# A change to a kernel

A Trainium2 kernel in raw Bass. Each change is traced through the code before it is run; then its result is given, and at the end why.

## The inputs

From the reference program:

~~~python
D_MODEL = 1024
BATCH = 1
SEQ = 256
DEPTH = 1
GRID_W = 64
CTX_LEN = 256
HEAD_DIM = 64
ROPE_THETA = 10000.0
NORM_EPS = 1e-6
Q_BLOCK = 128
DIFF_HEADS = 4
DIFF_V_DIM = 2 * HEAD_DIM
DIFF_WIDTH = DIFF_HEADS * DIFF_V_DIM
GQA_Q_HEADS = 8
GQA_KV_HEADS = 2
GQA_GROUP = GQA_Q_HEADS // GQA_KV_HEADS
GQA_WIDTH = GQA_Q_HEADS * HEAD_DIM
MIX_WIDTH = DIFF_WIDTH + GQA_WIDTH
GQA_KV_WIDTH = GQA_KV_HEADS * HEAD_DIM
IN_COLS = 3 * DIFF_WIDTH + GQA_WIDTH + 2 * GQA_KV_WIDTH
_IN_SPLITS = (DIFF_WIDTH, 2 * DIFF_WIDTH, 3 * DIFF_WIDTH,
              3 * DIFF_WIDTH + GQA_WIDTH, 3 * DIFF_WIDTH + GQA_WIDTH + GQA_KV_WIDTH)
PEER_HEADS = 8
PEER_N_KEYS = 128
PEER_N_EXPERTS = PEER_N_KEYS * PEER_N_KEYS
PEER_QUERY_DIM = 256
PEER_HALF = PEER_QUERY_DIM // 2
PEER_TOPK = 16
PEER_CHUNK = 128
DEPTH_2 = 2
MIX_WIDTH_2 = D_MODEL
FOURIER_WIDTH = MIX_WIDTH_2 // 2
N_HEADS = (MIX_WIDTH_2 - FOURIER_WIDTH) // HEAD_DIM
N_KV_HEADS = 2
KV_GROUP = N_HEADS // N_KV_HEADS
BLOCK = 128
def setup_inputs(seed=0):
    out = dict(first_inputs(seed))
    for name, value in second_inputs(seed + 1).items():
        if name != "x":
            out[name + "_2"] = value
    return out
def setup_inputs(seed=0):
    import zlib
    import numpy as np
    out = dict(_drawn_inputs(seed))
    spreads = {}
    factors = {'norm1_g': 8.0,
     'norm2_g': 8.0,
     'diff_lq1': 8.0,
     'diff_lq2': 3.224,
     'diff_subln_g': 7.713,
     'gqa_q_norm_g': 8.0,
     'gqa_k_norm_g': 8.0,
     'peer_wq': 3.511,
     'peer_subkeys': 3.488,
     'peer_u': 3.946,
     'peer_v': 3.521,
     'norm1_2': 3.694,
     'b_fourier_2': 3.774,
     'q_norm_2': 8.0,
     'k_norm_2': 8.0,
     'sink_2': 8.0,
     'g_fourier_out_2': 6.167,
     'g_attn_out_2': 5.327,
     'norm2_2': 5.524,
     'conv_b_2': 5.462}
    for name, (base, spread) in spreads.items():
        noise = np.random.default_rng([zlib.crc32(name.encode()), seed]).standard_normal(out[name].shape)
        drawn = base * np.exp(spread * noise) if base else spread * noise
        out[name] = __import__('jax').numpy.asarray(drawn.astype(out[name].dtype))
    for name, factor in factors.items():
        out[name] = (out[name] * factor).astype(out[name].dtype)
    return out
~~~

## The kernel

This version passes the check below. Parts that the changes do not touch are left out, as marked.

~~~python
from contextlib import ExitStack
import numpy as np
import concourse.bass as bass
from concourse import mybir
F32 = mybir.dt.float32
F32R = mybir.dt.float32r
U32 = mybir.dt.uint32
ALU = mybir.AluOpType
ACT = mybir.ActivationFunctionType
AX = mybir.AxisListType
P = 128
D = 1024
S = 256
NC = S // P
KD = D // P
EPS = 1e-6
HD = 64
# ... lines 18 to 23 left out
NKEY = 128
LAYERS = 2
FF = 2816
FT = FF // P
FW = 512
NEG = -3.0e38
# ... lines 30 to 39 left out
IN_PIECES = (4, 2, 4, 4, 4)
IP = sum(IN_PIECES)
def in_end(b):
# ... lines 43 to 49 stand in the diff
PIECE = 1024
PIECES = 3
SPLIT = [(0, 4), (1, 2), (2, 4), (5, 4), (6, 4)] + [(7 + j, 4) for j in range(UP)] \
    + [(7 + UP + j, min(4, FT - 4 * j)) for j in range(DOWN)]
# ... lines 54 to 59 left out
P_O, P_UP, P_DOWN = slot_end(2), slot_end(6), slot_end(6 + UP)
assert slot_end(5) == P_O + 6
assert PL % PIECES == 0
S_NORM1, S_NORM2 = 0, 8
S_TILES = 16
MIX_TILES = ((0, 0, 0), (0, 1, 5), (1, 0, 2), (1, 1, 5))
NS = 16
GROUP = 4
GROUPS = TOPK // GROUP
STAGES = NC * PH
# ... lines 70 to 76 stand in the diff
    for name, w in widths.items():
        out[name] = (at, w)
        at += w
    return out, at
CO, CW = offsets(CONST)
LO, LW = offsets(LPAR)
# ... lines 83 to 86 left out
TB = 4
# ... lines 88 to 90 left out
class Chain:
    def __init__(self, eng, sem, passed):
        self.eng, self.sem, self.passed, self.base, self.n = eng, sem, passed, 0, 0
    def run(self, ins, settle=False):
        ins.then_inc(self.sem, 1)
        self.n += 1
        self.eng.wait_ge(self.sem, self.base + self.n)
        if settle:
            self.eng.sem_inc(self.passed, 1)
# ... lines 100 to 105 left out
def program(nc, x, ctx, const, lpar, b1w, wq, sk, uv, lw, out):
    with ExitStack() as stack:
        def sb(name, shape, dt=F32):
            return stack.enter_context(nc.sbuf_tensor(name, shape, dt))
        def sem(name):
            return stack.enter_context(nc.semaphore(name))
        ring = sb("ring", [P, RING, SLOT])
        with nc.sbuf_tensor("arena", [P, 82 * 256], F32) as arena, nc.sbuf_tensor("hT", [P, KD, S], F32) as hT, \
                nc.sbuf_tensor("skb", [P, 2 * PH * NKEY], F32) as skb, nc.sbuf_tensor("wqb", [P, KD, 256], F32) as wqb:
            pass
        arena_r = sb("arena_r", [P, 82 * 256], F32R)
        hH = sb("hH", [P, KD, S], F32R)
# ... lines 118 to 120 left out
        xr = sb("xr", [P, NC, D])
        cst = sb("cst", [P, CW])
        lps = sb("lps", [P, LAYERS, LW])
        lp = sb("lp", [P, LW])
# ... lines 125 to 130 left out
        ps = stack.enter_context(nc.psum_tensor("ps", [P, 8, 512], F32))
# ... lines 132 to 139 left out
        def con(name):
            at, w = CO[name]
            return cst[:, at:at + w]
        def lpv(name):
            at, w = LO[name]
            return lp[:, at:at + w]
        ident = con("ident")
        small_at = [0]
        def small(*shape):
            n = int(np.prod(shape))
            a = sm[:, small_at[0]:small_at[0] + n]
            small_at[0] += n
            return a.rearrange("p (a b) -> p a b", a=shape[0]) if len(shape) == 2 else a
# ... lines 153 to 194 left out
        g2b = wqb[:, 0:4, :].rearrange("p a b -> p (a b)")
# ... lines 196 to 198 left out
        urow = area(8, NC, FW)
        qraw2 = area(12, NC, 512)
        kraw2 = area(16, NC, 128)
        qrow2 = area(17, NC, 512)
        krow2 = area(21, NC, 128)
        vrow2 = area(22, NC, 128)
# ... lines 205 to 216 left out
        hL = area(44, KD, S, of=arena_r)
# ... lines 218 to 228 left out
        modc = small(48, 2)
        scA = small(8, 2)
        sc2 = small(8)
        ss = small(32)
        mean = small(32)
        inv = small(32)
        root = small(32)
        tmp = small(32)
        rstd = small(32)
        lam = small(4)
        nmx = small(2, 2)
# ... lines 240 to 245 stand in the diff
        prob = sb("prob", [P, 2, TOPK])
        dots = sb("dots", [P, 2, TOPK])
# ... lines 248 to 261 left out
        const_in, const2_in, x_in, ctx_in, lpar_in, sk_in, wq_in = (sem(n) for n in (
            "const_in", "const2_in", "x_in", "ctx_in", "lpar_in", "sk_in", "wq_in"))
        slot_in = [sem(f"slot_in{i}") for i in range(RING)]
        act_step, dve_step, passed, pool_passed = sem("act_step"), sem("dve_step"), sem("passed"), sem("pool_passed")
        fills = sem("fills")
# ... lines 267 to 269 left out
        sq_done, var_ready, root_done = sem("sq_done"), sem("var_ready"), sem("root_done")
# ... lines 271 to 289 left out
        pair_free = sem("pair_free")
        dots_ready, gelu_done, w_ready = sem("dots_ready"), sem("gelu_done"), sem("w_ready")
# ... lines 292 to 297 stand in the diff
        act_prod, act_hi = sem("act_prod"), sem("act_hi")
        l_sc, l_masked, l_mx, l_exp, l_pt, l_pto, l_pv, l_pvo = (sem(n) for n in (
            "l_sc", "l_masked", "l_mx", "l_exp", "l_pt", "l_pto", "l_pv", "l_pvo"))
        yt_done, yt_out = sem("yt_done"), sem("yt_out")
        l_yf, l_yfo, l_fo, l_oo, l_x = (sem(n) for n in ("l_yf", "l_yfo", "l_fo", "l_oo", "l_x"))
        up_mid, up_conv, silu_done, act_ready = (sem(n) for n in ("up_mid", "up_conv", "silu_done", "act_ready"))
        dn_out, l_par, out_done = sem("dn_out"), sem("l_par"), sem("out_done")
        block = stack.enter_context(nc.Block())
        def slot(n):
            return ring[:, n % RING, :].rearrange("p (k n) -> p k n", k=KD)
# ... lines 308 to 318 left out
        def transposes(pe, g0, tiles, off=0):
# ... lines 320 to 325 left out
        def leave(eng, ops, g0, parity, off=0):
# ... lines 327 to 357 left out
        def first_high(act, *pieces):
            for p in pieces:
# ... lines 360 to 363 left out
                nc.scalar.activation(wHa[p % PIECES], first_raw(p), ACT.Copy).then_inc(a_hi, 1)
# ... lines 365 to 371 left out
        def mod_high(act, *pieces):
            for p in pieces:
# ... lines 374 to 379 left out
                nc.scalar.activation(wHm[p % PIECES], mod_raw(p), ACT.Copy).then_inc(m_hi, 1)
# ... lines 381 to 387 left out
        def row_tiles(rows, n=NC):
# ... lines 389 to 395 left out
        def in_high(act, *pieces):
            for p in pieces:
# ... lines 398 to 402 left out
                nc.scalar.activation(in_buffers(p)[0][p % PIECES], in_raw(p), ACT.Copy).then_inc(in_hi, 1)
        def in_rest(dve, *pieces):
            for p in pieces:
                dve.wait_ge(in_hi, p + 1)
                high, low = in_buffers(p)
# ... lines 408 to 414 left out
        def out_high(act, *pieces):
            for p in pieces:
# ... lines 417 to 420 left out
                nc.scalar.activation(wHo[p % PIECES], out_raw(p), ACT.Copy).then_inc(wo_hi, 1)
# ... lines 422 to 436 left out
        def weight_high(act, l, *pieces):
            for p in pieces:
                j, q = PIECE_AT[p]
                if q == 0:
                    wait_lslot(act, l, j)
                if p >= PIECES:
                    act.wait_ge(piece_used, l * PL + p - PIECES + 1)
                if P_O <= p < P_UP:
                    for kk in range(2):
                        cols_, k = slice(kk * 512, (kk + 1) * 512), 2 * q + kk
                        last = nc.scalar.activation(wH[p % PIECES][:, cols_], piece_raw(p)[:, cols_], ACT.Copy,
                                                    scale=lpv("gmix")[:, k:k + 1])
                    last.then_inc(w_hi, 1)
                    continue
                nc.scalar.activation(wH[p % PIECES], piece_raw(p), ACT.Copy).then_inc(w_hi, 1)
        def weight_rest(dve, l, *pieces):
            for p in pieces:
                dve.wait_ge(w_hi, l * PL + p + 1)
                if P_O <= p < P_UP:
                    for kk in range(2):
                        cols_, k = slice(kk * 512, (kk + 1) * 512), 2 * PIECE_AT[p][1] + kk
                        last = nc.vector.scalar_tensor_tensor(wL[p % PIECES][:, cols_], piece_raw(p)[:, cols_],
                                                              lpv("gmix")[:, k:k + 1],
                                                              wH[p % PIECES][:, cols_].bitcast(F32),
                                                              ALU.mult, ALU.subtract)
                    last.then_inc(w_lo, 1)
# ... lines 463 to 476 stand in the diff
            return dst[:, 4 * half:4 * half + 4, c * P:(c + 1) * P], ps[:, bank, :].rearrange("p (k n) -> p k n", k=4)
        def mix_high(act, l, i):
            dst, src = mix_part(mixH, i)
            act.wait_ge(mix_tile, l * 4 + i + 1)
            nc.scalar.activation(dst, src, ACT.Copy).then_inc(mix_hi, 1)
# ... lines 482 to 487 left out
        def act_pt(act, m):
# ... lines 489 to 491 left out
            nc.scalar.activation(PT[:, m % 2, 0, :], ps[:, 4, :], ACT.Copy).then_inc(pt_act, 1)
        def heads_norm1(dve, V, run, variance, newton, rotate, cos1, sin1, rt, piece):
            dve.wait_ge(sq_done, 2)
# ... lines 495 to 513 left out
        def _(sp):
            head = CO["lam"][0]
            sp.dma_start(cst[:, 0:head], const[:, 0:head]).then_inc(const_in, 16)
            def b1_used(n):
                if n < MOD_A:
                    sp.wait_ge(a_raw, n + 1)
                    sp.wait_ge(a_lo, 2 * (n + 1))
                elif n < MOD_A + IN1:
                    sp.wait_ge(in_lo, in_end(n - MOD_A))
                elif n < OUT_AT:
                    sp.wait_ge(m_lo, 4 * (n - MOD_A - IN1 + 1))
                else:
                    sp.wait_ge(wo_lo, 4 * (n - OUT_AT + 1))
            def l_used(l, j):
                if j == 3:
                    sp.wait_ge(yt_done, l * 4 + 4)
                elif j == 4:
                    sp.wait_ge(l_yf, l * 2 + 2)
                else:
                    sp.wait_ge(w_lo, l * PL + slot_end(j))
            def load_layer(l, j):
# ... lines 535 to 538 left out
                sp.dma_start(ring[:, n % RING, 0:w], src).then_inc(slot_in[n % RING], 16)
            for n in range(B1_SLOTS):
# ... lines 541 to 543 left out
                sp.dma_start(ring[:, n % RING, 0:w], b1w[n, :, 0:w]).then_inc(slot_in[n % RING], 16)
                if n == 1:
                    sp.dma_start(ctxr, ctx.rearrange("(c p) d -> p c d", p=P)).then_inc(ctx_in, 16)
                    sp.dma_start(xr[:, :, :], x.rearrange("(c p) d -> p c d", p=P)).then_inc(x_in, 16)
                if n == MOD_A + 1:
                    sp.dma_start(cst[:, head:CW], const[:, head:CW]).then_inc(const2_in, 16)
            sp.dma_start(lps[:, :, :], lpar.rearrange("l p n -> p l n")).then_inc(lpar_in, 16)
            sp.wait_ge(modcol_done, MOD_A + MOD_B)
            sp.dma_start(wqb[:, :, :], wq[0, :, :].rearrange("p (k n) -> p k n", k=KD)).then_inc(wq_in, 16)
            sp.wait_ge(in_used, IP)
            sp.dma_start(skb[:, :], sk).then_inc(sk_in, 16)
            with sp.Fori(1, PH) as h:
                sp.wait_ge(q_done, h)
                sp.dma_start(wqb[:, :, :], wq[bass.ds(h, 1), :, :].rearrange("a p (k n) -> (a p) k n", k=KD))\
                    .then_inc(wq_in, 16)
            sp.wait_ge(pair_in[NS - 1], 16 * STAGES)
            for j in range(RING):
                sp.wait_ge(pair_free, NS + TOPK * (STAGES - 1) + 2 * j + 2)
                load_layer(0, j)
            with sp.Fori(0, LAYERS - 1) as l:
# ... lines 564 to 566 left out
                for j in range(RING):
                    l_used(l, LSLOTS - RING + j)
                    load_layer(l + 1, j)
# ... lines 570 to 576 stand in the diff
        def _(pool):
            nc.gpsimd.memset(sil2[:, :, 2:4], 0.0).then_inc(fills, 1)
            nc.gpsimd.memset(zero, 0.0).then_inc(fills, 1)
            nc.gpsimd.memset(ones, 1.0).then_inc(fills, 1)
            def gather(n, c, k):
                pool.wait_ge(pair_free, TOPK * n + k + 1)
                pool.sem_inc(pool_passed, 1)
                pool.indirect_dma_start(pairs_at[k], None, uv,
                                        bass.IndirectOffsetOnAxis(ap=ids[:, c, k:k + 1], axis=0))\
                    .then_inc(pair_in[k], 16)
            def stage(n, c):
                pool.wait_ge(ids_ready, n + 1)
                pool.sem_inc(pool_passed, 1)
# ... lines 590 to 593 left out
            pool.sem_inc(pool_passed, 1)
            for k in range(TOPK):
                if k == 4:
                    pool.wait_ge(mod_used, MOD_C)
                    pool.sem_inc(pool_passed, 1)
                gather(0, 0, k)
            stage(1, 1)
# ... lines 601 to 606 stand in the diff
            def mod_rows(i, bank):
                n = i + IN1 + OUT1
                wait_slot(pe, n)
                for k in range(KD):
                    last = nc.tensor.matmul(ps[0:2, bank, :], sil2[:, k, 0:2], slot(n)[:, k, :],
                                            start=(k == 0), stop=(k == KD - 1))
# ... lines 613 to 643 left out
            def norm1_tiles(*tiles):
                for k in tiles:
                    if k >= TB:
                        pe.wait_ge(n1_lo, k - TB + 1)
# ... lines 648 to 650 left out
            pe.wait_ge(fills, 1)
# ... lines 652 to 667 left out
            for p, (b, q) in enumerate(IN_AT):
# ... lines 669 to 682 left out
                for j in IN_CHUNKS[b]:
                    dst = ps[:, IN_BANK[b] + j, 0:w]
                    for kk in range(kp):
                        k, cols_ = q * kp + kk, slice(kk * w, (kk + 1) * w)
                        high, low = whole_high[p % PIECES][:, cols_], whole_low[p % PIECES][:, cols_]
# ... lines 688 to 760 left out
            pe.wait_ge(fills, 3)
# ... lines 762 to 768 left out
            for k in range(KD):
                if k >= TB:
                    pe.wait_ge(o_lo, k - TB + 1)
# ... lines 772 to 799 left out
            def keys(h):
# ... lines 801 to 809 left out
                for c in range(NC):
                    for s in range(2):
                        at = (2 * c + s) * NKEY
# ... lines 813 to 856 left out
            with pe.Fori(0, LAYERS) as l:
# ... lines 858 to 860 left out
                    pe.wait_ge(tile_dve, off + (T_BASE + g) // 2)
                def group(bank, w, lhs, rhs, n):
# ... lines 863 to 876 stand in the diff
                    for dst, ah, al, cols_, first, end in triples:
                        nc.tensor.matmul(dst, ah, wH[p % PIECES][:, cols_], start=first, stop=False, skip_group_check=True)
# ... lines 879 to 882 left out
                def rows_by(p0, w, banks, high, rest, g0=None):
                    kp = PIECE // w
                    for q in range(KD // kp):
                        if g0 is not None:
                            pe.wait_ge(lo_out, l * S_TILES + g0 + (q + 1) * kp)
                        products(p0 + q, [
# ... lines 889 to 896 stand in the diff
                rows_by(6, 512, (4, 5), hH, hL)
                pe.wait_ge(lproj_out, l * 6 + 6)
                for f in range(4):
                    g = T_BASE + L_AT + f
                    tile_free(pe, g, off)
                    for c in range(NC):
                        last = nc.tensor.matmul(ps[:, g % TB, :], urow[:, c, f * P:(f + 1) * P],
                                                con("dfts")[:, c * 512:(c + 1) * 512], start=(c == 0), stop=(c == 1))
# ... lines 905 to 951 left out
                def turned(m):
# ... lines 953 to 955 left out
                    for g in range(2):
                        for kc in range(NC):
                            at = (2 * g + kc) * P
                            last = nc.tensor.transpose(ps[:, 6 + m % 2, at:at + P], E2[:, m % 2, at:at + P], ident)
                    last.then_inc(l_pt, 1)
                def mix_tiles(i):
# ... lines 962 to 970 left out
                    for k in range(4):
                        at = half * 512 + k * P
# ... lines 973 to 1004 left out
                mix_products(2)
                mix_products(3)
# ... lines 1007 to 1014 stand in the diff
                    for t in range(2):
                        p = P_UP + 2 * ft + t
                        pe.wait_ge(w_lo, l * PL + p + 1)
# ... lines 1018 to 1024 stand in the diff
                            last = nc.tensor.matmul(dst, wL[p % PIECES][:, k * P:(k + 1) * P], hH[:, k, :], start=False,
                                                    stop=(k == KD - 1))
                        last.then_inc(piece_used, 1)
                pe.wait_ge(l_oo, 4 * l + 4)
                for k in range(FT):
                    pe.wait_ge(act_ready, l * FT + k + 1)
# ... lines 1031 to 1037 stand in the diff
            act.wait_ge(const_in, 16)
            nc.scalar.activation(silu, con("c2").rearrange("p (k v) -> p k v", v=2), ACT.Exp, scale=-1.0)\
                .then_inc(silu_exp, 1)
            def table(func):
                chain.run(nc.scalar.activation(unused, con("ident")[:, 0:1], func))
            def squares(rows, acc, j0, n=NC, waste=junk):
                for j in range(n):
                    ins = nc.scalar.activation(waste, rows[:, j, :], ACT.Square, accum_out=acc[:, j0 + j:j0 + j + 1])
                    chain.run(ins)
            def roots(n, call):
                act.wait_ge(var_ready, call)
                nc.scalar.activation(root[:, 0:n], inv[:, 0:n], ACT.Sqrt).then_inc(root_done, 1)
            def mod_row_out(i, bank):
# ... lines 1051 to 1060 left out
                nc.scalar.activation(mod_row(i), ps[0:4 if mod_split(i) else 2, bank, :], ACT.Copy).then_inc(modrow_out, 1)
# ... lines 1062 to 1066 left out
            act.sem_inc(sq_done, 1)
# ... lines 1068 to 1084 left out
            def rows_out(b, j):
                src = ps[:, IN_BANK[b] + j, :]
                if b == 0:
                    nc.scalar.activation(krow[:, j, 0:512], src, ACT.Copy).then_inc(proj_act, 1)
                elif b == 1:
                    nc.scalar.activation(gkraw[:, j, :], src[:, 0:128], ACT.Copy)
                    nc.scalar.activation(vrow[:, j, 512:640], src[:, 128:256], ACT.Copy).then_inc(proj_act, 1)
                elif b == 2:
                    nc.scalar.activation(gqraw[:, j - 2, :], src, ACT.Copy).then_inc(proj_act, 1)
                else:
                    nc.scalar.activation(vrow[:, j, 0:512], src, ACT.Copy).then_inc(proj_act, 1)
# ... lines 1096 to 1107 left out
            nc.scalar.activation(sqq, gqraw, ACT.Square).then_inc(sq_done, 1)
# ... lines 1109 to 1137 left out
            nc.scalar.activation(E[:, 0, :, :], orow[:, :, 0:512], ACT.Square).then_inc(sq_done, 1)
# ... lines 1139 to 1152 left out
            act.sem_inc(sq_done, 1)
# ... lines 1154 to 1200 left out
            squares(xr, ss, 0, 1, waste=junk_h)
            act.sem_inc(sq_done, 1)
            roots(2, 5)
            with act.Fori(0, LAYERS) as l:
# ... lines 1205 to 1218 stand in the diff
                    act.wait_ge(piece_used, l * PL + slot_end(b))
# ... lines 1220 to 1231 stand in the diff
                        nc.scalar.activation(sqq2, qraw2, ACT.Square).then_inc(sq_done, 1)
                        weight_high(act, l, 8, 9)
                        roots(20, l * 4 + 7)
# ... lines 1235 to 1240 left out
                for m in range(8):
# ... lines 1242 to 1250 left out
                    if m < 4:
                        act.wait_ge(yt_done, l * 4 + m + 1)
                        nc.scalar.activation(yT[:, m, :], ps[:, 5, 0:S], ACT.Copy).then_inc(yt_out, 1)
# ... lines 1254 to 1258 left out
                    nc.scalar.activation(PT2[:, m % 2, :], ps[:, 6 + m % 2, :], ACT.Copy).then_inc(l_pto, 1)
# ... lines 1260 to 1268 left out
                mix_square(1, 1).then_inc(sq_done, 1)
# ... lines 1270 to 1275 left out
                act.sem_inc(sq_done, 1)
# ... lines 1277 to 1281 left out
                def gate(ft):
                    act.wait_ge(up_conv, l * 2 * FT + 2 * ft + 2)
                    if ft >= 2:
                        act.wait_ge(act_ready, l * FT + ft - 1)
                    nc.scalar.activation(sig[:, ft % 2, :], conv[:, ft % 2, 0, :], ACT.Silu).then_inc(silu_done, 1)
                def act_high(ft):
                    act.wait_ge(act_prod, l * FT + ft + 1)
                    nc.scalar.activation(actH[:, ft, :], sig[:, ft % 2, :], ACT.Copy).then_inc(act_hi, 1)
                for ft in range(FT):
                    for t in range(2):
                        p = P_UP + 2 * ft + t
                        act.wait_ge(piece_used, l * PL + p + 1)
                        if ft >= 2 and t == 0:
                            act.wait_ge(act_prod, l * FT + ft - 1)
# ... lines 1296 to 1309 left out
        def _(dve):
# ... lines 1311 to 1313 left out
            def variance(n, width):
                run(V.tensor_scalar(mean[:, 0:n], ss[:, 0:n], 1.0 / width, EPS, ALU.mult, ALU.add))
                V.reciprocal(inv[:, 0:n], mean[:, 0:n]).then_inc(var_ready, 1)
            def newton(n, call):
                dve.wait_ge(root_done, call)
                run(V.tensor_tensor(tmp[:, 0:n], root[:, 0:n], root[:, 0:n], ALU.mult))
                run(V.tensor_tensor(tmp[:, 0:n], tmp[:, 0:n], mean[:, 0:n], ALU.mult))
                run(V.tensor_scalar(tmp[:, 0:n], tmp[:, 0:n], -0.5, 1.5, ALU.mult, ALU.add))
                run(V.tensor_tensor(rstd[:, 0:n], root[:, 0:n], tmp[:, 0:n], ALU.mult))
# ... lines 1323 to 1343 left out
            dve.sem_inc(pair_free, NS)
# ... lines 1345 to 1355 left out
            dve.wait_ge(sq_done, 1)
# ... lines 1357 to 1374 left out
            V.tensor_tensor(scA, scA, con("n1g").unsqueeze(2).broadcast_to([P, 8, 2]), ALU.mult).then_inc(modA_ready, 1)
# ... lines 1376 to 1391 left out
            V.reduce_sum(lam[:, 2:4], hot[:, 0:128].rearrange("p (a b) -> p a b", a=2), axis=AX.X).then_inc(lam_sum, 1)
            cos1 = con("cos1").rearrange("p (c d) -> p c d", c=2)
            sin1 = con("sin1").rearrange("p (c d) -> p c d", c=2)
            rt = [xn1[:, 0, 0:512], xn1[:, 0, 512:1024]]
            dve.wait_ge(n1_done, KD)
            def rotated(b, j, count):
                dst = krow[:, j, 0:512] if b == 0 else qrow[:, j - 2, 0:512]
                rotate(dst, ps[:, IN_BANK[b] + j, :], cos1[:, j - 2, :], sin1[:, j - 2, :], 8, 2, rt).then_inc(proj_dve, 1)
# ... lines 1400 to 1411 left out
            dve.sem_inc(qk_ready, 1)
# ... lines 1413 to 1422 left out
            def attn_probs(m):
# ... lines 1424 to 1436 left out
                else:
                    dve.sem_inc(probs_ready, 1)
# ... lines 1439 to 1477 left out
            dve.wait_ge(sq_done, 3)
# ... lines 1479 to 1490 left out
            for k in range(KD):
                dve.wait_ge(o_hi, k + 1)
                src, high = ps[:, k % TB, 0:S], oH[:, k, :].bitcast(F32)
# ... lines 1494 to 1500 left out
            def square_of_chunk1():
                run(V.tensor_tensor_reduce(out=junk_v, in0=xr[:, 1, :], in1=xr[:, 1, :], scale=1.0, scalar=0.0,
                                           op0=ALU.mult, op1=ALU.add, accum_out=ss[:, 1:2]))
            def gated(row, banks, call0):
                for i, (c, n, bank) in enumerate(banks):
                    dst = xr[:, c, n * 512:(n + 1) * 512]
                    t = hot
                    run(V.tensor_tensor(t, ps[:, bank, :], row[:, n * 512:(n + 1) * 512], ALU.mult))
                    V.tensor_tensor(dst, dst, t, ALU.add).then_inc(wo_out, 1)
                    dve.wait_ge(wo_out, call0 + i + 1)
# ... lines 1511 to 1516 left out
            dve.wait_ge(sq_done, 4)
# ... lines 1518 to 1529 left out
            def topk(n, h, c):
                dve.wait_ge(s_done, h + 1)
                dve.sem_inc(passed, 1)
                for s in range(2):
                    top16(sval[:, s, :], sidx[:, s, :], ps[:, 1, (2 * c + s) * NKEY:(2 * c + s + 1) * NKEY])
                dve.sem_inc(topk_read, 1)
# ... lines 1536 to 1557 left out
            def products(n, c, ends=ENDS):
                for g, end in enumerate(ends):
                    start = ends[g - 1] if g else 0
                    for k in range(start, end):
                        dve.wait_ge(pair_in[k], 16 * n + 16)
                        V.tensor_tensor_reduce(out=urows[k], in0=urows[k], in1=hrow[:, c, :],
                                               scale=1.0, scalar=0.0, op0=ALU.mult, op1=ALU.add,
# ... lines 1565 to 1585 left out
            for k in range(8):
                last = V.tensor_scalar(diag2[:, k, :], ident, modc[:, 40 + k, 0:1], None, ALU.mult)
            last.then_inc(gd_ready, 1)
            products(STAGES - 1, 1, LAST_ENDS)
# ... lines 1590 to 1627 stand in the diff
                variance(20, HD)
                weight_rest(dve, l, P_O - 2, P_O - 1)
                newton(20, l * 4 + 7)
                for raw, r0, nh, gain in ((qraw2, 0, 16, "qn"), (kraw2, 16, 4, "kn")):
                    r3 = raw.rearrange("p c (h d) -> p (c h) d", d=HD)
                    run(V.tensor_tensor(r3, r3, rstd[:, r0:r0 + nh].unsqueeze(2).broadcast_to([P, nh, HD]), ALU.mult))
                    run(V.tensor_tensor(r3, r3, lpv(gain).unsqueeze(1).broadcast_to([P, nh, HD]), ALU.mult))
                for c in range(NC):
                    run(rotate(krow2[:, c, :], kraw2[:, c, :], cos2[:, c, :], sin2[:, c, :], 2, 1, rope_t2))
                    last = rotate(qrow2[:, c, :], qraw2[:, c, :], cos2[:, c, :], sin2[:, c, :], 8, 1, rope_t2)
# ... lines 1638 to 1649 left out
                def fourier_rows(c):
                    dve.wait_ge(l_yf, 2 * l + c + 1)
                    V.tensor_tensor(mixr[:, c, 0:512], ps[:, 5, :], lpv("bf"), ALU.add).then_inc(l_yfo, 1)
# ... lines 1653 to 1692 left out
                dve.wait_ge(sq_done, l * 4 + 8)
# ... lines 1694 to 1696 left out
                def mixed(half, n, bank):
                    dve.wait_ge(piece_used, l * PL + P_O + 4 * half + 2 * n + 2)
# ... lines 1699 to 1716 left out
                def gated_value(ft):
                    dve.wait_ge(silu_done, l * FT + ft + 1)
                    V.tensor_tensor(sig[:, ft % 2, :], sig[:, ft % 2, :], conv[:, ft % 2, 1, :], ALU.mult)\
                        .then_inc(act_prod, 1)
                def act_rest(ft):
                    dve.wait_ge(act_hi, l * FT + ft + 1)
                    V.tensor_tensor(actL[:, ft, :], sig[:, ft % 2, :], actH[:, ft, :].bitcast(F32), ALU.subtract)\
                        .then_inc(act_ready, 1)
                for ft in range(FT):
                    for t in range(2):
                        dve.wait_ge(up_mid, l * 2 * FT + 2 * ft + t + 1)
# ... lines 1728 to 1733 left out
                        weight_rest(dve, l, P_UP + 2 * ft + t + PIECES)
                    dve.wait_ge(up_conv, l * 2 * FT + 2 * ft + 2)
# ... lines 1736 to 1739 left out
                act_rest(FT - 2)
                gated_value(FT - 1)
                act_rest(FT - 1)
                weight_rest(dve, l, *range(P_DOWN + PIECES, PL))
                dve.wait_ge(piece_used, (l + 1) * PL)
# ... lines 1745 to 1752 stand in the diff
    if split:
        freq = (np.float32(theta) ** (-np.arange(half, dtype=np.float32) / np.float32(half))).astype(np.float32)
        row, col = np.arange(n) // 64, np.arange(n) % 64
# ... lines 1756 to 1759 left out
    cos = np.concatenate([np.concatenate([np.cos(a), np.cos(a)], 1) for a in ang], 1)
    sin = np.concatenate([np.concatenate([-np.sin(a), np.sin(a)], 1) for a in ang], 1)
# ... lines 1762 to 1766 left out
def kernel(**inp):
# ... lines 1768 to 1770 left out
    def chunks(m):
        return m.reshape(NC, P, -1).transpose(1, 0, 2).reshape(P, -1)
    def cols(vec):
        return vec.reshape(-1, P).T
    def rows(vec):
        return np.broadcast_to(vec.reshape(1, -1), (P, vec.size))
# ... lines 1777 to 1787 left out
    cos1, sin1 = table(S, HD // 2, 10000.0, True)
    cos2, sin2 = table(S, HD, 10000.0, False)
    q, k = np.arange(S)[:, None], np.arange(S)[None, :]
    mask = np.where(np.abs(q - k) <= 128, 0.0, NEG).astype(np.float32)
    cs, sn = dft(S, S ** -0.5)
    cd, sd = dft(FW, FW ** -0.5)
    const = dict(
        ident=np.eye(P, dtype=np.float32),
        c2=np.stack([cols(a["c"][0]), cols(a["c_ctx"])], axis=2).reshape(P, -1),
        bmod=cols(a["b_mod"][0]), n1g=cols(a["norm1_g"][0]), n2g=cols(a["norm2_g"][0]),
        subg=a["diff_subln_g"][0].reshape(P, 1),
        lam=rows(np.concatenate([a[n][0] for n in ("diff_lq1", "diff_lq2", "diff_lk1", "diff_lk2")])),
# ... lines 1800 to 1806 stand in the diff
    parts = dict(dq=win[:, 0:512], dk=win[:, 512:1024], dv=win[:, 1024:1536],
                 gq=swap_heads(win[:, 1536:2048], 1), kv=win[:, 2048:2304])
    wout = np.concatenate([wout[0:512], swap_heads(wout[512:1024], 0)], axis=0)
# ... lines 1810 to 1829 left out
        lw.append(np.stack([slot_of(m) for m in s]))
# ... lines 1831 to 1846 left out
~~~

## The check

Each version is built for the chip and then run in the instruction-level simulator with its race detector on. The run must end, and the outputs must be finite and agree with the reference within bounds. A version can fail by a data race, a semaphore race, a deadlock, NaN or inf, wrong values, a read of memory that it has not written, or a refusal by the build. The simulator fills memory that was never written with NaN and refuses most reads of bytes that still belong to an earlier tile.

## Change 1, to the kernel above

~~~diff
--- before.py
+++ after.py
@@ -43,7 +43,7 @@
     return sum(IN_PIECES[:b + 1])
 UP = FF // 256
 DOWN = (FT + 3) // 4
-LAYER_STEPS = 75 + 2 * FT
+LAYER_STEPS = 78 + 2 * FT
 LSLOTS = 3 + 1 + 1 + 2 + UP + DOWN
 assert LSLOTS % RING == 0
 HALF_SLOTS = (1, 4, LSLOTS - 1)
@@ -70,7 +70,7 @@
 ENDS = tuple(GROUP * (g + 1) for g in range(GROUPS))
 LAST_ENDS = (4, 8, 12, 14, 15, 16)
 CONST = dict(ident=128, c2=16, bmod=48, n1g=8, n2g=8, subg=1, sum4=2, lam=256, gqn=64, gkn=64,
-             cos1=128, sin1=128, cos2=128, sin2=128, iota=16, mask=512, dfts=1024, fg=1024)
+             cos1=128, sin1=128, cos2=128, sin2=128, iota=16, mask=512, dfts=1024, fg=1024, fgc=8)
 LPAR = dict(n1=8, n2=8, qn=64, kn=64, sink=8, gmix=8, bf=512, conv=FT * 8)
 def offsets(widths):
     out, at = {}, 0
@@ -240,6 +240,8 @@
         zs = small(2, 2)
         rz = small(2, 2)
         rzl = small(1)
+        rs1 = small(2)
+        pre = small(2)
         zk = small(2, 2)
         unused = small(1)
         best = sb("best", [P, 2, TOPK])
@@ -292,6 +294,7 @@
         diag_ready = sem("diag_ready")
         x_final = sem("x_final")
         l_rows, lproj_out, l_qk = (sem(n) for n in ("l_rows", "lproj_out", "l_qk"))
+        l_half, l_scale, l_unit = sem("l_half"), sem("l_scale"), sem("l_unit")
         w_hi, w_lo, piece_used = sem("w_hi"), sem("w_lo"), sem("piece_used")
         stile_done, hi_out, lo_out = sem("stile_done"), sem("hi_out"), sem("lo_out")
         mix_tile, mix_hi, mix_lo = sem("mix_tile"), sem("mix_hi"), sem("mix_lo")
@@ -463,14 +466,16 @@
                     continue
                 nc.vector.tensor_tensor(wL[p % PIECES], piece_raw(p), wH[p % PIECES].bitcast(F32), ALU.subtract)\
                     .then_inc(w_lo, 1)
-        def tiles_high(act, l, g0, dst, gain):
-            for k in range(KD):
+        def stile(g0, k):
+            return ps[:, (0, 1, 2, 3, 6, 7, 0, 1)[k] if g0 == S_NORM1 else k, 0:S]
+        def tiles_high(act, l, g0, dst, gain, tiles=range(KD)):
+            for k in tiles:
                 act.wait_ge(stile_done, l * S_TILES + g0 + k + 1)
-                nc.scalar.activation(dst[:, k, :], ps[:, k % TB, 0:S], ACT.Copy, scale=gain[:, k:k + 1]).then_inc(hi_out, 1)
-        def tiles_rest(dve, l, g0, dst, high, gain):
-            for k in range(KD):
+                nc.scalar.activation(dst[:, k, :], stile(g0, k), ACT.Copy, scale=gain[:, k:k + 1]).then_inc(hi_out, 1)
+        def tiles_rest(dve, l, g0, dst, high, gain, tiles=range(KD)):
+            for k in tiles:
                 dve.wait_ge(hi_out, l * S_TILES + g0 + k + 1)
-                nc.vector.scalar_tensor_tensor(dst[:, k, :], ps[:, k % TB, 0:S], gain[:, k:k + 1],
+                nc.vector.scalar_tensor_tensor(dst[:, k, :], stile(g0, k), gain[:, k:k + 1],
                                                high[:, k, :].bitcast(F32), ALU.mult, ALU.subtract).then_inc(lo_out, 1)
         def mix_part(dst, i):
             half, c, bank = MIX_TILES[i]
@@ -570,7 +575,7 @@
             for j in range(RING, LSLOTS):
                 l_used(LAYERS - 1, j - RING)
                 load_layer(LAYERS - 1, j)
-            sp.wait_ge(l_x, LAYERS + 1)
+            sp.wait_ge(dn_out, 4 * LAYERS)
             sp.dma_start(out.rearrange("(c p) d -> p c d", p=P), xr[:, :, :]).then_inc(out_done, 16)
             sp.wait_ge(out_done, 16)
         @block.gpsimd
@@ -601,6 +606,10 @@
             with pool.Fori(1, PH) as i:
                 stage(i * 2, 0)
                 stage(i * 2 + 1, 1)
+            pool.wait_ge(l_unit, 1)
+            pool.sem_inc(pool_passed, 1)
+            nc.gpsimd.memset(con("fg"), 1.0).then_inc(fills, 1)
+            nc.gpsimd.memset(pre, 1.0).then_inc(fills, 1)
         @block.tensor
         def _(pe):
             pe.wait_ge(const_in, 16)
@@ -863,14 +872,18 @@
                     for k in range(n):
                         last = nc.tensor.matmul(ps[:, bank, 0:w], lhs(k), rhs(k), start=(k == 0), stop=(k == n - 1))
                     return last
-                def split_tiles(g0, rows):
+                def split_tiles(rows):
                     for k in range(KD):
-                        g = g0 + k
-                        if g % KD >= TB:
-                            pe.wait_ge(lo_out, l * S_TILES + g - TB + 1)
                         for c in range(NC):
-                            last = nc.tensor.matmul(ps[:, k % TB, c * P:(c + 1) * P], rows[:, c, k * P:(k + 1) * P],
+                            last = nc.tensor.matmul(stile(S_NORM2, k)[:, c * P:(c + 1) * P], rows[:, c, k * P:(k + 1) * P],
                                                     scale_diag[:, c, :], start=True, stop=True)
+                        last.then_inc(stile_done, 1)
+                def raw_tiles(*tiles):
+                    for k in tiles:
+                        if k >= 6:
+                            pe.wait_ge(lo_out, l * S_TILES + S_NORM1 + k - 5)
+                        for c in range(NC):
+                            last = nc.tensor.transpose(stile(S_NORM1, k)[:, c * P:(c + 1) * P], xr[:, c, k * P:(k + 1) * P], ident)
                         last.then_inc(stile_done, 1)
                 def products(p, triples):
                     pe.wait_ge(w_lo, l * PL + p + 1)
@@ -889,8 +902,10 @@
                             (ps[:, banks[c], 0:w], high[:, q * kp + kk, c * P:(c + 1) * P],
                              rest[:, q * kp + kk, c * P:(c + 1) * P], slice(kk * w, (kk + 1) * w),
                              q + kk == 0, q * kp + kk == KD - 1) for c in range(NC) for kk in range(kp)])
-                pe.wait_ge(l_rows, 2 * l + 1)
-                split_tiles(S_NORM1, xr)
+                pe.wait_ge(l_half, 2 * l + 1)
+                raw_tiles(0, 1, 2, 3)
+                pe.wait_ge(l_half, 2 * l + 2)
+                raw_tiles(4, 5, 6, 7)
                 rows_by(0, 512, (4, 5), hH, hL, S_NORM1)
                 rows_by(4, 256, (6, 7), hH, hL)
                 pe.wait_ge(lproj_out, l * 6 + 2)
@@ -1007,8 +1022,8 @@
                 pe.wait_ge(mix_lo, l * 4 + 4)
                 for i in range(4, 8):
                     mix_products(i)
-                pe.wait_ge(l_rows, 2 * l + 2)
-                split_tiles(S_NORM2, xr)
+                pe.wait_ge(l_rows, l + 1)
+                split_tiles(xr)
                 for ft in range(FT):
                     if ft >= 2:
                         pe.wait_ge(up_conv, l * 2 * FT + 2 * (ft - 2) + 2)
@@ -1018,7 +1033,7 @@
                         dst = ps[:, 2 * (ft % 2) + t, 0:S]
                         for k in range(KD):
                             if ft == 0 and t == 0:
-                                pe.wait_ge(lo_out, l * S_TILES + S_NORM2 + max(k + 1, TB + 1))
+                                pe.wait_ge(lo_out, l * S_TILES + S_NORM2 + k + 1)
                             high = wH[p % PIECES][:, k * P:(k + 1) * P]
                             nc.tensor.matmul(dst, high, hH[:, k, :], start=(k == 0), stop=False)
                             nc.tensor.matmul(dst, high, hL[:, k, :], start=False, stop=False)
@@ -1031,7 +1046,6 @@
                     products(P_DOWN + k, [
                         (ps[:, 4 + 2 * n + c, :], actH[:, k, c * P:(c + 1) * P], actL[:, k, c * P:(c + 1) * P],
                          slice(n * 512, (n + 1) * 512), k == 0, k == FT - 1) for c in range(NC) for n in range(2)])
-                pe.wait_ge(dn_out, 4 * l + 4)
         @block.scalar
         def _(act):
             chain = Chain(act, act_step, passed)
@@ -1205,14 +1219,19 @@
                 off = l * (L_TILES // 2)
                 chain.enter(l, 9)
                 table(ACT.Sqrt)
+                weight_high(act, l, 0)
+                act.wait_ge(l_par, l + 1)
+                tiles_high(act, l, S_NORM1, hH, lpv("n1"), range(4))
+                weight_high(act, l, 1)
+                tiles_high(act, l, S_NORM1, hH, lpv("n1"), range(4, KD))
+                weight_high(act, l, 2)
                 act.wait_ge(l_x, l + 1)
                 squares(xr, ss, 0, 1)
                 act.sem_inc(sq_done, 1)
+                weight_high(act, l, 3)
                 roots(2, l * 4 + 6)
-                weight_high(act, l, 0)
-                act.wait_ge(l_par, l + 1)
-                tiles_high(act, l, S_NORM1, hH, lpv("n1"))
-                weight_high(act, l, 1, 2, 3, 4)
+                weight_high(act, l, 4)
+                act.wait_ge(l_scale, l + 1)
                 for b in range(3):
                     if b == 1:
                         weight_high(act, l, 5, 6, 7)
@@ -1220,12 +1239,13 @@
                     for c in range(NC):
                         src = ps[:, 4 + (2 * b + c) % 4, :]
                         if b == 0:
-                            nc.scalar.activation(qraw2[:, c, :], src, ACT.Copy).then_inc(lproj_out, 1)
+                            nc.scalar.activation(qraw2[:, c, :], src, ACT.Copy, scale=rs1[:, c:c + 1]).then_inc(lproj_out, 1)
                         elif b == 1:
-                            nc.scalar.activation(kraw2[:, c, :], src[:, 0:128], ACT.Copy)
-                            nc.scalar.activation(vrow2[:, c, :], src[:, 128:256], ACT.Copy).then_inc(lproj_out, 1)
+                            nc.scalar.activation(kraw2[:, c, :], src[:, 0:128], ACT.Copy, scale=rs1[:, c:c + 1])
+                            nc.scalar.activation(vrow2[:, c, :], src[:, 128:256], ACT.Copy, scale=rs1[:, c:c + 1])\
+                                .then_inc(lproj_out, 1)
                         else:
-                            nc.scalar.activation(urow[:, c, :], src, ACT.Copy).then_inc(lproj_out, 1)
+                            nc.scalar.activation(urow[:, c, :], src, ACT.Copy, scale=rs1[:, c:c + 1]).then_inc(lproj_out, 1)
                     if b == 1:
                         act.wait_ge(lproj_out, l * 6 + 4)
                         nc.scalar.activation(sqk2, kraw2, ACT.Square)
@@ -1590,38 +1610,56 @@
             dve.wait_ge(gb_done, 2)
             V.tensor_copy(g2b.rearrange("p (b n) -> p b n", b=2), ps[:, 2:4, :]).then_inc(gb_out, 1)
             dve.wait_ge(gb_out, 2)
+            dve.wait_ge(lpar_in, 16)
+            at = LO["n1"][0]
+            run(V.tensor_tensor(lps[:, 0, at:at + 8], lps[:, 0, at:at + 8], con("fgc"), ALU.mult))
             for c in range(NC):
                 dve.wait_ge(pair_free, NS + TOPK * (STAGES - 1 + c))
-                gated(g2b, [(c, n, 4 + 2 * c + n) for n in range(2)], 4 + 2 * c)
+                for n in range(2):
+                    gated(g2b, [(c, n, 4 + 2 * c + n)], 4 + 2 * c + n)
+                    if c == 1:
+                        dve.sem_inc(l_half, 1)
             square_of_chunk1()
             dve.wait_ge(sq_done, 5)
             variance(2, D)
             newton(2, 5)
-            for c in range(NC):
-                run(V.scalar_tensor_tensor(xr[:, c, :], xr[:, c, :], rstd[:, c:c + 1], con("fg"), ALU.mult, ALU.mult))
-            dve.wait_ge(lpar_in, 16)
+            run(V.tensor_copy(pre, rstd[:, 0:2]))
             cos2 = con("cos2").rearrange("p (c d) -> p c d", c=2)
             sin2 = con("sin2").rearrange("p (c d) -> p c d", c=2)
             mask = con("mask").rearrange("p (c n) -> p c n", c=2)
-            dve.sem_inc(l_x, 1)
             with dve.Fori(0, LAYERS) as l:
                 off = l * (L_TILES // 2)
                 chain.enter(l, LAYER_STEPS)
                 def normed(call):
                     square_of_chunk1()
-                    if call == 6:
-                        V.tensor_copy(lp[:, :], lps[:, bass.ds(l, 1), :].rearrange("p a n -> p (a n)")).then_inc(l_par, 1)
                     dve.wait_ge(sq_done, l * 4 + call)
                     variance(2, D)
                     newton(2, l * 4 + call)
                     for c in range(NC):
                         last = V.tensor_scalar(scale_diag[:, c, :], ident, rstd[:, c:c + 1], None, ALU.mult)
                     last.then_inc(l_rows, 1)
-                normed(6)
+                V.tensor_copy(lp[:, :], lps[:, bass.ds(l, 1), :].rearrange("p a n -> p (a n)")).then_inc(l_par, 1)
                 dve.wait_ge(l_par, l + 1)
                 weight_rest(dve, l, 0)
-                tiles_rest(dve, l, S_NORM1, hL, hH, lpv("n1"))
-                weight_rest(dve, l, *range(1, P_O - 2))
+                tiles_rest(dve, l, S_NORM1, hL, hH, lpv("n1"), range(4))
+                weight_rest(dve, l, 1)
+                tiles_rest(dve, l, S_NORM1, hL, hH, lpv("n1"), range(4, KD))
+                weight_rest(dve, l, 2)
+                dve.wait_ge(stile_done, l * S_TILES + S_NORM1 + KD)
+                dve.wait_ge(fills, 2 * l + 3)
+                for c in range(NC):
+                    run(V.scalar_tensor_tensor(xr[:, c, :], xr[:, c, :], pre[:, c:c + 1], con("fg"), ALU.mult, ALU.mult))
+                dve.sem_inc(l_x, 1)
+                weight_rest(dve, l, 3)
+                square_of_chunk1()
+                dve.wait_ge(sq_done, l * 4 + 6)
+                variance(2, D)
+                weight_rest(dve, l, 4)
+                newton(2, l * 4 + 6)
+                run(V.tensor_tensor(rs1, rstd[:, 0:2], pre, ALU.mult))
+                dve.sem_inc(l_scale, 1)
+                dve.sem_inc(l_unit, 1)
+                weight_rest(dve, l, *range(5, P_O - 2))
                 dve.wait_ge(sq_done, l * 4 + 7)
                 run(V.tensor_reduce(ss[:, 0:16], sqq2.rearrange("p c (h d) -> p (c h) d", d=HD), AX.X, ALU.add))
                 run(V.tensor_reduce(ss[:, 16:20], sqk2.rearrange("p c (h d) -> p (c h) d", d=HD), AX.X, ALU.add))
@@ -1745,8 +1783,9 @@
                 for i in range(4):
                     dst = xr[:, i % 2, (i // 2) * 512:(i // 2 + 1) * 512]
                     V.tensor_tensor(dst, dst, ps[:, 4 + i, :], ALU.add).then_inc(dn_out, 1)
-                dve.wait_ge(dn_out, 4 * l + 4)
-                dve.sem_inc(l_x, 1)
+                    if i % 2 == 1:
+                        dve.wait_ge(dn_out, 4 * l + i + 1)
+                        dve.sem_inc(l_half, 1)
                 chain.leave(LAYERS)
 def table(n, d, theta, split):
     half = d // 2
@@ -1800,7 +1839,7 @@
         gqn=rows(a["gqa_q_norm_g"][0]), gkn=rows(a["gqa_k_norm_g"][0]),
         cos1=chunks(cos1), sin1=chunks(sin1), cos2=chunks(cos2), sin2=chunks(sin2),
         iota=rows(np.arange(16, dtype=np.float32)), mask=chunks(mask),
-        dfts=chunks(np.concatenate([cs, sn], axis=1)), fg=rows(a["final_norm_g"]),
+        dfts=chunks(np.concatenate([cs, sn], axis=1)), fg=rows(a["final_norm_g"]), fgc=cols(a["final_norm_g"]),
         sum4=np.tile(np.eye(2, dtype=np.float32), (P // 2, 1)))
     const = np.ascontiguousarray(np.concatenate([const[n] for n in CONST], axis=1))
     win, wout, wmod = a["w_in"][0], a["w_out"][0], a["w_mod"][0]
~~~

### Trace

1. Hunks in order.
- Constants: `LAYER_STEPS` goes from 75 to 78 (+2*FT); `fgc=8` is appended to `CONST`.
- `small`: `rs1` and `pre`, two columns each. Semaphores: `l_half`, `l_scale`, `l_unit`.
- `stile` sets banks 0,1,2,3,6,7,0,1 for norm 1 and 0..7 for norm 2; `tiles_high` and `tiles_rest` take a tile range.
- SP: the final wait becomes `dn_out` at 4*LAYERS.
- Pool: after `l_unit`, memsets of `fg` and `pre`, each incrementing `fills`.
- PE: `raw_tiles` transposes unnormalized `xr`; `split_tiles` serves norm 2 only; `l_rows` is counted once a layer; the `lo_out` wait of the first up piece is loosened; the trailing `dn_out` wait is removed.
- ACT: piece 0 and the tiles precede `l_x`; projections are scaled by `rs1`.
- DVE: the final norm before the loop moves into the loop; `lps` is multiplied by `fgc`; `l_half` is raised before the loop and after the down adds.

2. Chain count. Old `normed(6)` ran one square, one variance step and four Newton steps: 6. The new body runs two `xr` products, the square, variance, four Newton steps and `rs1`: 9. The difference of 3 matches 78. ACT still has one table and one square here, so its 9 stands.

3. Arithmetic. At l=0, `lps` holds n1*fg, so `hH`+`hL` represent raw x * fg * n1, transposed. DVE forms `xr = xr*pre*fg`, computes `rstd` of that, and sets `rs1 = rstd*pre`. The row scale commutes with the projection, so the values are right. At l=1, Pool has set `fg` and `pre` to 1. `fgc` is last in `CONST`, and the host concatenates in that order. A [P,1] scale pointer is legal for ACTIVATE according to the Trainium skill's ScalarE page. Closed.

4. Pool memsets. DVE raises `l_unit` after `run` of `rs1`, the last layer-0 reader of `pre`; the `fg` products are also chained. `fills` has 3 at the start and becomes 5. DVE waits for 3 at l=0 and 5 at l=1, through `2 * l + 3`. Pool needs only `l_unit` >= 1. Two memsets on SBUF are legal there. Closed.

5. `l_half`. Before the loop, c=1 with n=0 gives 1 and n=1 gives 2; each `gated` call waits on `wo_out` 4+2c+n+1, the same numbers as before. In a layer, i=1 waits for `dn_out` 4l+2 and i=3 for 4l+4. PE waits for 1,2 at l=0 and 3,4 at l=1. Columns 0:512 of both chunks are final at the odd value, and tiles 0..3 use only those. DVE may write columns 512:1024 meanwhile, which are disjoint.

6. Norm 1 banks. Tiles 4 and 5 use banks 6 and 7 after the second half's reads finished. Tile 6 waits for `lo_out` 1 (bank 0) and tile 7 for 2 (bank 1). `rows_by(0, ...)` reaches `lo_out` 8 before `rows_by(4, ...)` writes banks 6 and 7. At the end of a layer, banks 4 and 5 have been read by i=0,1 before any `l_half`. Removing PE's `dn_out` wait is covered by the `l_half` waits. Closed.

7. Norm 2 banks. Eight tiles use eight banks after `l_rows` l+1. The up product at k=0 writes bank 0 after `lo_out` 8+1, when tile 0 has been read by both engines; bank 1 is written only after k=7's wait for 16. Closed.

8. Is there a deadlock in the new ordering? ACT: piece 0, tiles 0..3, piece 1, tiles 4..7, piece 2, `l_x`, square, piece 3, roots, piece 4, `l_scale`. DVE: rests 0, tiles, 1, tiles, 2, products, `l_x`, rest 3, square, variance, rest 4, Newton, `l_scale`. Rest 3 follows ACT's square and piece 3, which needs `piece_used` 1; PE supplies that after all raw tiles and `w_lo` 1. Rest 4 follows roots, whose `var_ready` is already raised. No cycle. Projections wait for `piece_used` slot_end(0), reached with rests 0..3. Closed.

9. `xr` products on DVE. DVE waits for `stile_done` 8, so PE has finished the transposes. ACT squares after `l_x`. The final output waits for `dn_out` 8, raised by the completion of all adds. Closed.

10. Weight buffers, since ACT's old `l_x` wait has moved. The new start of ACT's loop is `chain.enter(l, 9)`, `table(ACT.Sqrt)`, `weight_high(act, l, 0)`. What guards `wH[0]` at l=1? In `weight_high`, the reuse wait stands under `if p >= PIECES:`, so p=0 has none. `wait_lslot` covers only the arrival of the source.
`PL % PIECES == 0`, so the previous layer's piece PL-3 is also in `wH[0]`. Its readers are DVE's `weight_rest` (the `ALU.subtract`) and PE's `products(PL-3)` on the down pass.

11. Which earlier wait might order them? ACT's last piece, PL-1, waits for `piece_used` (0*PL)+PL-1-3+1 = PL-3, which means pieces 0..PL-4 are used. Piece PL-3 needs PL-2. The source slot of (1,0) is loaded after `l_used(0, LSLOTS - RING)`. In the passing code `l_used` there waits for `w_lo` at the end of that earlier slot, not for the last down pieces. So the DMA gives no such edge.
The old order was safe: `act.wait_ge(l_x, l + 1)` stood first, and DVE raised `l_x` after `dve.wait_ge(piece_used, (l + 1) * PL)`. In the new order that DVE wait still precedes `l_half`, and so protects pieces 1 and 2, because ACT first passes `stile_done` for tiles 0..3. Piece 0 stands before any of that.
The end of ACT's loop (lines 1296 to 1309) and `Chain.enter` are left out. Nothing printed adds a wait for `piece_used` (l+1)*PL on ACT, and the old code needed none there.

12. At l=0, does the same move hurt? ACT's preceding `roots(2, 5)` waits for `var_ready` 5, after DVE's gated reads and squares, and no layer piece precedes piece 0. Only l=1 is exposed. On DVE, rest 0 follows its own `piece_used` wait, so `wL[0]` is safe.

13. Moved scratch writes. ACT's `squares` writes `junk`, and DVE's `square_of_chunk1` writes `junk_v`, now after `hH`, `hL` and three weight buffers are live. The addresses of both scratch areas are left out, so this stays undecided. The total width of `sm` is also left out.

14. Weighing. Bank reuse, counts and arithmetic close. The outstanding fault is ACT's layer-1 write of piece 0 to `wH[0]`, with no printed edge from PE's and DVE's layer-0 reads of piece PL-3. The engines run independently, and the Trainium skill's overview says only semaphores order them. The forecast is a data race on `wH[0]` at the turn from layer 0 to layer 1, with the reservation that the left-out tail of ACT's loop could hold a wait.

Verdict before the run: it fails with a data race (chance of passing: 24 in 100).

### Result

The version failed with a data race.

~~~text
RaceCondition: Single-core race (core 0)
WRITE(arena_r) without proper synchronization with prior op READ(arena_r) which is PE instruction #3439, but this WRITE is only synchronized with PE instructions through #3430.
Prior Instruction I-4659 :  PE Matmult out=[dt.float32@ps_set+2560:[[4096, 128], [1, 512]]] in=[dt.float32r@arena_r_set+14848:[[20992, 128], [1, 512]], dt.float32r@arena_r_set+10624:[[20992, 128], [1, 128]]] start_tensor_calc=False stop_tensor_calc=False tile_size=(128, 128) tile_position=(0, 0) 
Current Instruction I-5523 : ACT Activation wait:S[slot_in3]>=R[Activation_tmp_5520] out=[dt.float32r@arena_r_set+14848:[[20992, 128], [1, 1024]]] in=[dt.float32@ring_set+12288:[[16384, 128], [1, 1024]], 0, 1, 0] func=ActivationFunctionType.Copy  update:S[w_hi]++1
~~~

## Trying a fix

Steps 10 and 11 found it: ACT #I-5523 writes `wH[0]` at `arena_r` +14848 while PE #3439 may still be reading that buffer; ACT is ordered only through #3430. ACT needs an edge from layer 0's last products; `l_half`, raised after DVE's full `piece_used` wait, supplies it.

~~~diff
--- before.py
+++ after.py
@@ -1220,4 +1220,5 @@
                 chain.enter(l, 9)
                 table(ACT.Sqrt)
+                act.wait_ge(l_half, 2 * l + 1)
                 weight_high(act, l, 0)
                 act.wait_ge(l_par, l + 1)
~~~

At layer 1 the count 3 comes after DVE's wait for all PL products, so pieces 0 to 2 and `hH` are free. At layer 0 the count 1 precedes the loop. DVE reaches both counts without layer-l work from ACT, so no cycle arises, and no chain count changes. The remaining risk is a fault hidden at layer 1, likely in scratch placement, but layer 0 already exercised most of the new order. Chance of passing: 84 in 100.

The patched version passed the check.

The run confirms that one wait closes the race; the patched version was not run on a chip. The patch cures the fault and keeps the early tiles. It asks for slightly more than piece PL-3: the last two pieces' products and two of DVE's adds must also finish, so piece 0 gives up its overlap with them. `act.wait_ge(piece_used, l * PL)` would be a narrower place to mend, not tried.

## Why change 1 failed

The rule is in the Trainium skill's overview: engines run independently and synchronize only through semaphores. A buffer that another engine reads may be rewritten only when its last reads are ordered before the write, by a wait that counts them or by a chain of waits that reaches back to them. Before the change, `act.wait_ge(l_x, l + 1)` stood ahead of every weight piece in ACT's loop, and DVE raised `l_x` after waiting for every product of the previous layer. Change 1 puts `weight_high(act, l, 0)` ahead of that wait, and piece 0 has no reuse wait of its own. On a chip (not run) weights could be overwritten mid-product.

The trace in hindsight. The forecast was right, and steps 10 and 11 decided it.

Step 11's reservation about the left-out end of ACT's loop and `Chain.enter` is settled: the message shows no ordering edge there. Step 13's doubt about `junk`, `junk_v` and the width of `sm` rested on left-out lines; the patched version leaves all three as change 1 has them, and the check finds nothing there. Step 12's claim that only l=1 is exposed also leaned on unseen buffer placement. The new wait asks for 1 at l=0, a count raised before `var_ready` 5, so it adds no order there, and the check still passes.

To carry over. When work at the top of a loop is moved ahead of a wait, list everything that wait also ordered across the loop's turn, above all rotating buffers whose first few uses skip their own reuse wait.
